# A change to a kernel

A Trainium2 kernel in Tile. Each change is traced through the code before it is run; then its result is given, and at the end why.

## The inputs

From the reference program:

~~~python
D_MODEL = 2048
BATCH = 1
SEQ = 256
DEPTH = 1
DEEPNORM_ALPHA = (2.0 * DEPTH) ** 0.25
DEEPNORM_BETA = (8.0 * DEPTH) ** -0.25
LN_EPS = 1e-5
RMS_EPS = 1e-6
ROPE_THETA = 10000.0
NEG_INF = -1e30
Q_BLOCK = 128
D_FF = 5632
FFN_RES_WEIGHT = 0.5
MLA_HEADS = 8
MLA_Q_RANK = 512
MLA_KV_RANK = 256
MLA_NOPE_DIM = 128
MLA_ROPE_DIM = 64
MLA_V_DIM = 128
NSA_HEADS = 8
NSA_KV_HEADS = 2
NSA_HEAD_DIM = 128
NSA_GROUP = NSA_HEADS // NSA_KV_HEADS
CMP_BLOCK = 32
CMP_STRIDE = 16
CMP_HIDDEN = 256
SEL_BLOCK = 64
SEL_TOPK = 16
WINDOW = 512
N_BRANCH = 3
FORCE_BONUS = 1e4
MIX_WIDTH = MLA_HEADS * MLA_V_DIM + NSA_HEADS * NSA_HEAD_DIM
NSA_KV_WIDTH = NSA_KV_HEADS * NSA_HEAD_DIM
IN_SIZES = (MLA_Q_RANK, MLA_KV_RANK, MLA_ROPE_DIM, NSA_HEADS * NSA_HEAD_DIM,
            NSA_KV_WIDTH, NSA_KV_WIDTH, NSA_KV_WIDTH, NSA_KV_WIDTH, NSA_KV_WIDTH, NSA_KV_WIDTH,
            N_BRANCH * NSA_HEADS)
IN_COLS = sum(IN_SIZES)
kernel_name = "hybrid_mla_nsa_macaron_deepnorm"
~~~

The reference program's inputs, by name, type and shape:

~~~text
x: float32 [1, 256, 2048]
ffn1_w_gate: float32 [1, 2048, 5632]
ffn1_w_up: float32 [1, 2048, 5632]
ffn1_w_down: float32 [1, 5632, 2048]
ln1_g: float32 [1, 2048]
ln1_b: float32 [1, 2048]
w_in: float32 [1, 2048, 3416]
mla_q_norm_g: float32 [1, 512]
mla_w_uq: float32 [1, 512, 1536]
mla_kv_norm_g: float32 [1, 256]
mla_w_ukv: float32 [1, 256, 2048]
nsa_gate_b: float32 [1, 24]
nsa_cmp_pe_k: float32 [1, 32, 128]
nsa_cmp_w1_k: float32 [1, 4096, 256]
nsa_cmp_w2_k: float32 [1, 256, 128]
nsa_cmp_pe_v: float32 [1, 32, 128]
nsa_cmp_w1_v: float32 [1, 4096, 256]
nsa_cmp_w2_v: float32 [1, 256, 128]
w_out: float32 [1, 2048, 2048]
ln2_g: float32 [1, 2048]
ln2_b: float32 [1, 2048]
ffn2_w_gate: float32 [1, 2048, 5632]
ffn2_w_up: float32 [1, 2048, 5632]
ffn2_w_down: float32 [1, 5632, 2048]
ln3_g: float32 [1, 2048]
ln3_b: float32 [1, 2048]
~~~

## The kernel

This version passes the check below. Parts that the changes do not touch are left out, as marked.

~~~python
import math
from contextlib import ExitStack
import numpy as np
import concourse.bass as bass
import concourse.tile as tile
from concourse import mybir
from concourse._compat import with_exitstack
from concourse.masks import make_identity
F32 = mybir.dt.float32
F32R = mybir.dt.float32r
AF = mybir.ActivationFunctionType
OP = mybir.AluOpType
AX = mybir.AxisListType
PSUM = bass.MemoryType.PSUM
P = 128
D = 2048
S = 256
NT = S // P
FF = 5632
KD = D // P
NCH = 512
ALPHA = 2.0 ** 0.25
LN_EPS = 1e-5
RMS_EPS = 1e-6
NEG = -1e30
HD = 128
QR, KVR, RD = 512, 256, 64
NCMP = 15
CB, CS = 32, 16
O_CKV, O_KR, O_Q, O_KC, O_KS, O_KW, O_G = 512, 768, 832, 1856, 2368, 2880, 3392
KT = 2
HEAD, SPARE = 8, 2
NM = 8
NW = 9
GATE, GATE7 = (0, 1, 2, 3, 4, 5, 6, 7), (2, 4, 5)
UP, UP7 = (0, 1, 3, 2, 4, 6, 5, 7), (1, 2, 4, 5)
LATE = (0, 3, 1, 6, 2, 4, 5, 7)
DOWN, DOWN7 = (4, 0, 1, 5, 2, 3, 6, 7), (0, 1, 2, 3)
FIRST = ("kn", "km", "lm", "ln")
DFF, DLAST, DTR, DEV, DLN, DSM = 4, 2, 7, 2, 4, 4
@with_exitstack
def layer(ctx: ExitStack, tc: tile.TileContext, a: dict, out: bass.AP):
    nc = tc.nc
    PE, V, A, G = nc.tensor, nc.vector, nc.scalar, nc.gpsimd
    const = ctx.enter_context(tc.tile_pool(name="const", bufs=1))
    rawp = ctx.enter_context(tc.tile_pool(name="rawp", bufs=5))
    sump = ctx.enter_context(tc.tile_pool(name="sump", bufs=3))
    hip = ctx.enter_context(tc.tile_pool(name="hip", bufs=6))
    lop = ctx.enter_context(tc.tile_pool(name="lop", bufs=6))
    tp = ctx.enter_context(tc.tile_pool(name="tp", bufs=16))
    work = ctx.enter_context(tc.tile_pool(name="work", bufs=2))
    att = ctx.enter_context(tc.tile_pool(name="att", bufs=1))
    stat = ctx.enter_context(tc.tile_pool(name="stat", bufs=3))
    bank = ctx.enter_context(tc.tile_pool(name="bank", bufs=8, space=PSUM))
    f = lambda t: t.bitcast(F32)
    W = {n: (a.get(n), (k // P) // KT, w) for n, (k, w) in _CHUNKS.items()}
    W2 = {n: (a[n + "_2"], (FF if "down" in n else D) // P // KT) for n in _PAIRED}
    def am(dt=F32):
        return att.tile([P, 8, P], dt, name="m", bufs=NM)
    def am2(dt=F32):
        m = am(dt)
        return m[:, 0:4, :], m[:, 4:8, :]
    def wk(shape):
        w = work.tile([P, NCH], F32, name="w", bufs=NW)
        if len(shape) == 3:
            return w[:, :shape[1] * shape[2]].rearrange("p (a b) -> p a b", a=shape[1])
        return w
    def bcast(src, n):
        return bass.AP(tensor=src.tensor, offset=src.offset, ap=[[0, P], [1, n]])
    def split(hi, lo, src):
        A.copy(hi, src)
        V.tensor_tensor(lo, src, f(hi), op=OP.subtract)
    def mm3(ps, x, wh, wl, first, last):
        xh, xl = x
        PE.matmul(ps, xh, wh, start=first, stop=False)
        PE.matmul(ps, xh, wl, start=False, stop=False)
        PE.matmul(ps, xl, wh, start=False, stop=last)
    lanes, now, flags, held = {}, [0], {}, [False]
    def until(*names):
        while any(n not in flags or flags[n] > now[0] for n in names):
            yield 1
    def flag(*name):
        flags[name] = now[0] + DEV
    def spawn(gen, lane=None):
        lanes.setdefault(lane if lane is not None else object(), []).append([now[0], gen])
    def steps():
        for q in list(lanes):
            while lanes[q] and lanes[q][0][0] <= now[0]:
                d = next(lanes[q][0][1], None)
                if d is not None:
                    lanes[q][0][0] = now[0] + d
                else:
                    lanes[q].pop(0)
                    if lanes[q]:
                        lanes[q][0][0] = now[0]
            if not lanes[q]:
                del lanes[q]
    def tick(n):
        for _ in range(n):
            now[0] += 1
            steps()
    def drain(*which):
        while any(q in lanes for q in which) if which else lanes:
            tick(1)
    turn = [0]
    def new_raw():
        turn[0] += 1
        return (sump if turn[0] % 8 >= 5 else rawp).tile([P, KT, NCH], F32, name="sum" if turn[0] % 8 >= 5 else "raw")
    ahead = {}
    def load(w, c, pc, spare=False):
        if (id(w), c, pc[0]) in ahead:
            return ahead.pop((id(w), c, pc[0]))
        ap, pairs, n = w[:3]
        paired = len(w) > 3
        k0, kn = pc[0], len(pc)
        assert pc == list(range(k0, k0 + kn)) and k0 // KT == pc[-1] // KT
        r0 = (c * pairs + k0 // KT) * P
        raw = new_raw()
        order = list(range(kn))
        if paired:
            r0 = (c // 2 * pairs + k0 // KT) * P
            src = w[3][r0:r0 + P].rearrange("p (i j n) -> p i j n", i=2, j=2)[:, :, c % 2, :]
            if c % 2:
                order = order[::-1]
            if kn < KT:
                at = k0 % KT if c % 2 == 0 else 1 - k0 % KT
                src = src[:, at:at + 1]
            nc.sync.dma_start(raw[:, :kn, :n], src)
        else:
            nc.sync.dma_start(raw[:, :kn, :n], ap[r0:r0 + P].rearrange("p (k n) -> p k n", k=KT)[:, k0 % KT:k0 % KT + kn])
        if spare:
            out = []
            for j in range(kn):
                hi, lo = (m.rearrange("p a b -> p (a b)")[:, :n] for m in am2(F32R))
                split(hi, lo, raw[:, j, :n])
                out.append((hi, lo))
            return [out[j] for j in order]
        hi = hip.tile([P, KT, NCH], F32R, name="whi")
        lo = lop.tile([P, KT, NCH], F32R, name="wlo")
        split(hi[:, :kn, :n], lo[:, :kn, :n], raw[:, :kn, :n])
        return [(hi[:, j, :n], lo[:, j, :n]) for j in order]
    def new_bank():
        return bank.tile([P, NCH], F32, name="bank")
    def gemm(x, w, c, ks, finish, head=0, tail=0, spare=0, first=KT, each=None, nxt=None):
        n = w[2]
        ps = [new_bank()[:, :n] for _ in range(NT)]
        pcs, i = [], 0
        while i < len(ks):
            step = first if i < KT else KT
            pcs.append(ks[i:i + step])
            i += step
        def go(t, pc, wp):
            for k, (hi, lo) in zip(pc, wp):
                mm3(ps[t], x(k, t), hi, lo, k == ks[0], k == ks[-1])
        mid = [pcs[i:i + 1] for i in range(head, len(pcs) - tail)]
        at = 0
        for r in ([pcs[:head]] if head else []) + mid + ([pcs[len(pcs) - tail:]] if tail else []):
            end = r[-1] is pcs[-1]
            held = []
            for pc in r:
                held.append((pc, load(w, c, pc, at == 0 and len(held) < spare)))
                go(0, *held[-1])
                if len(r) > 1:
                    tick(1)
            if end:
                if nxt:
                    ahead[id(nxt[0]), nxt[1], nxt[2]] = load(nxt[0], nxt[1], [nxt[2] + j for j in range(KT)])
                finish(0, ps[0])
            for h in held:
                go(1, *h)
                if len(r) > 1:
                    tick(1)
            if end:
                finish(1, ps[1])
            if len(r) == 1:
                tick(2)
            if each:
                each(at)
            at += 1
    def gemm2(x, xs, kps, seven, w, cp, finish, each=None, head=0, pre=None):
        src, pairs = W2[w]
        B, todo = {}, []
        s_at = [n for n, i in enumerate(kps) if i in seven]
        for i in kps:
            k, l = 2 * i, 2 * i + 1
            if i in seven:
                todo.append((i, [("p1", (k, 0), "kn"), ((0, 1), 3, "lm"), ((0, 0), (l, 0), "ln"), ("p5", 0, "t1"),
                                 ("p7", 2, "t3"), ("p6", 1, "t2"), ((1, 0), (l, 1), "t4")]))
            else:
                ops = {"kn": (k, 0), "lm": (l, 1), "ln": (l, 0), "km": (k, 1)}
                todo.append((i, [((t, ops[name][1]), (ops[name][0], t), name)
                                 for name in (FIRST if pre and not todo else ops) for t in range(NT)]))
        first, last = {}, {}
        for i, ops in todo:
            for o, op in enumerate(ops):
                first.setdefault(op[0], (i, o))
                last[op[0]] = (i, o)
        rest, heads = {}, []
        def weights(at, i):
            rows = src[(cp * pairs + i) * P:(cp * pairs + i + 1) * P]
            new = (lambda: rawp.tile([P, KT, NCH], F32, name="raw")) if seven else new_raw
            a_, b_ = new(), new()
            wt = {}
            def new_parts():
                if head and at == 0:
                    return [am(F32R).rearrange("p (k a) b -> p k (a b)", k=KT) for _ in range(2)]
                return hip.tile([P, KT, NCH], F32R, name="whi"), lop.tile([P, KT, NCH], F32R, name="wlo")
            def parts(v, names):
                n = len(names)
                hi, lw = new_parts()
                split(hi[:, :n], lw[:, :n], v[:, :n])
                for j in range(n):
                    wt[names[j]] = (hi[:, j], lw[:, j])
# ... lines 214 to 229 left out
            if i in seven:
                t13, t24 = (sump.tile([P, KT, NCH], F32, name="sum") for _ in range(2))
# ... lines 232 to 238 left out
        def mul(i, o, b, xp, name, wt):
            if b not in B:
                B[b] = new_bank()
            xp = sl(xs[i], xp) if isinstance(xp, int) else x(*xp)
            mm3(B[b], xp, *wt[name], first[b] == (i, o), last[b] == (i, o))
        for at, (i, ops) in enumerate(todo):
# ... lines 245 to 247 left out
            if at < head:
# ... lines 249 to 253 left out
                heads.append((i, ops, wt))
                if at == head - 1:
                    for i, ops, wt in heads:
                        for o, (b, xp, name) in enumerate(ops):
# ... lines 258 to 262 left out
            for o, (b, xp, name) in enumerate(ops):
                mul(i, o, b, xp, name, wt)
                if o == 3:
                    tick(1)
            if s_at and at == s_at[-1]:
                p1, q, u, z = (wk([P, NCH]) for _ in range(4))
                A.copy(p1, B["p1"])
                V.tensor_tensor(q, B["p6"], p1, op=OP.add)
                V.tensor_tensor(u, B["p7"], q, op=OP.add)
                V.tensor_tensor(q, B["p5"], q, op=OP.subtract)
                V.tensor_tensor(z, B["p5"], u, op=OP.subtract)
                rest = {(0, 0): p1, (0, 1): q, (1, 0): u, (1, 1): z}
            held[0] = bool(s_at) and s_at[0] - 1 <= at <= s_at[-1]
            tick(1)
            if each:
                each(at)
        for b in [(t, j) for t in range(NT) for j in range(2)]:
            if rest:
                V.tensor_tensor(rest[b], B[b], rest[b], op=OP.add)
            finish(*b, rest.get(b, B[b]))
    def new_T():
        return (tp.tile([P, 4, P], F32R, name="thi"), tp.tile([P, 4, P], F32R, name="tlo"))
    def sl(pair, j):
        return pair[0][:, j, :], pair[1][:, j, :]
    ident = const.tile([P, P], F32, name="ident")
    make_identity(nc, ident)
    y = [const.tile([P, D], F32, name=f"y{t}") for t in range(NT)]
    xT = {(kc, t): None for kc in range(4) for t in range(NT)}
    def sums(v):
        x11, x12, x21, x22 = v
        s = wk([P, 4, P])
        V.tensor_tensor(s[:, 0], x21, x22, op=OP.subtract)
        V.tensor_tensor(s[:, 1], s[:, 0], x11, op=OP.subtract)
        V.tensor_tensor(s[:, 2], x11, x21, op=OP.subtract)
        V.tensor_tensor(s[:, 3], s[:, 1], x12, op=OP.add)
        return s
    def parts(s):
        hl = am2(F32R)
        split(*hl, s)
        return hl
    xs0 = {}
    def load_x(k, n=2):
        raw = new_raw()[:, 0, :].rearrange("p (k n) -> p k n", k=KT)
        nc.sync.dma_start(raw[:, :n, :], a["xT"][k // KT * P:(k // KT + 1) * P, k % KT * S:(k % KT + n) * S]
                          .rearrange("p (k n) -> p k n", n=S))
        for t in range(NT):
            if k % 4 == 0:
                xT[k // 4, t] = new_T()
            hi, lo = xT[k // 4, t]
            j = k % 4
            split(hi[:, j:j + n, :], lo[:, j:j + n, :], raw[:, :n, t * P:(t + 1) * P])
        if k // KT in UP7:
            xs0[k // KT] = parts(sums([raw[:, j, t * P:(t + 1) * P] for t in range(NT) for j in range(2)]))
    def load_consts():
        c = {}
        kept = sum(w for n, w in _PACK if n[:2] != "w2")
        pack = const.tile([P, kept], F32, name="pack")
        nc.sync.dma_start(pack, a["pack"][:, :kept])
        at = 0
# ... lines 322 to 326 left out
        c["gate_b"] = const.tile([P, 24], F32, name="gate_b")
        G.dma_start(c["gate_b"], bcast(a["nsa_gate_b"], 24))
        z = const.tile([P, S], F32, name="cmask")
# ... lines 330 to 333 left out
        one = const.tile([P, NT, NCMP], F32, name="vmask")
        G.memset(one, 1.0)
        zero = const.tile([P, NT, NCMP], F32, name="nmask")
# ... lines 337 to 341 left out
        mh = const.tile([P, 1], F32, name="mhalf")
        G.memset(mh, -0.5)
        c["mhalf"] = mh
        return c
    def ffn(name, x, xs, done, begin=None, after=None, late=()):
        wg, wu, wd = (W[name + n] + (W2[name + n][0],) for n in ("_w_gate", "_w_up", "_w_down"))
        groups = [[0, 1, 2, 3], [4, 5, 6, 7], [8, 9, 10]]
        late = list(late)
        hT, hS, hs, sg = {}, {}, {}, {}
        def trans(cs, ready, want=()):
            for c in cs:
                v, sums_too = [], c in want
# ... lines 354 to 371 left out
        def gate(c0):
            def fin(t, j, r):
                A.activation(r, r, AF.Silu)
                sg[c0 + j, t] = r
            if c0:
                gemm2(x, xs, GATE, GATE7, name + "_w_gate", c0 // 2, fin)
                return
            def first(t, j, ps):
                sg[j, t] = wk([P, NCH])
                A.activation(sg[j, t], ps, AF.Silu)
            def rest(at):
                if begin and at == 7:
                    cst.update(load_consts())
# ... lines 385 to 388 left out
        def up(c0):
            def fin(t, j, r):
                hs[c0 + j, t] = sg[c0 + j, t]
                V.tensor_tensor(hs[c0 + j, t], r, sg[c0 + j, t], op=OP.mult)
            gemm2(x, xs, LATE if c0 in (4, 8) else UP, UP7, name + "_w_up", c0 // 2, fin, each=after if c0 == 0 else None)
            spawn(trans((c0, c0 + 1), now[0] + DFF, (0, 1, 4, 5, 9)), "T")
        def last():
            def fin(t, j, r):
                if j == 0:
                    A.activation(r, r, AF.Silu)
# ... lines 399 to 402 left out
            spawn(trans((10,), now[0] + DLAST), "T")
        def down(gi):
            grp = groups[gi]
            ks = list(range(grp[0] * 4, (grp[-1] + 1) * 4))
            xh = lambda k, t: sl(hT[k // 4, t], k % 4)
            def fin(t, n, ps):
                yc = y[t][:, n * NCH:(n + 1) * NCH]
                if gi == 0:
# ... lines 411 to 430 left out
    def rstd_of(v, eps):
        r = stat.tile([P, 1], F32, name="rstd")
        V.tensor_scalar(r, v, eps, None, op0=OP.add)
        G.tensor_tensor(r, r, cst["mhalf"], op=OP.pow)
        return r
    def ln_stats(t, n):
        if n == 0:
            st[t] = stat.tile([P, 4, 6], F32, name=f"bn{t}", bufs=1)
        V.bn_stats(st[t][:, n, :], y[t][:, n * NCH:(n + 1) * NCH])
    def norm_T(src, gcol, bcol, dst, k0):
        pt = new_bank().rearrange("p (a b) -> p a b", a=4)
        nj = src.shape[1] // P
        for j in range(nj):
            PE.transpose(pt[:, j, :], src[:, j * P:(j + 1) * P], ident)
        v = wk([P, 4, P])
        for j in range(nj):
            k = k0 + j
            if bcol is None:
                V.tensor_scalar(v[:, j, :], pt[:, j, :], gcol[:, k:k + 1], None, op0=OP.mult)
            elif j % 2:
                A.activation(v[:, j, :], pt[:, j, :], AF.Identity, bias=bcol[:, k:k + 1], scale=gcol[:, k:k + 1])
            else:
                V.tensor_scalar(v[:, j, :], pt[:, j, :], gcol[:, k:k + 1], bcol[:, k:k + 1], op0=OP.mult, op1=OP.add)
        split(dst[0][:, :nj, :], dst[1][:, :nj, :], v[:, :nj, :])
        return v
    def ln_rows(t, eps):
        mv = stat.tile([P, 2], F32, name="mv")
        V.bn_aggr(mv, st[t].rearrange("p a b -> p (a b)"))
        return mv[:, 0:1], rstd_of(mv[:, 1:2], eps)
    def ln(t, name, eps, x, xs=None):
        yc = [y[t][:, n * NCH:(n + 1) * NCH] for n in range(4)]
        with tc.high_priority():
            mu, r = ln_rows(t, eps)
            mr = stat.tile([P, 1], F32, name="mr")
            V.scalar_tensor_tensor(mr, mu, -1.0, r, op0=OP.mult, op1=OP.mult)
            for n in range(4):
                if n % 2 == 0:
                    V.tensor_scalar(yc[n], yc[n], mu, r, op0=OP.subtract, op1=OP.mult)
                else:
                    A.activation(yc[n], yc[n], AF.Identity, bias=mr, scale=r)
        yield DLN
        for n in range(4):
            x[n, t] = new_T()
            v = norm_T(yc[n], cst[name + "_g"], cst[name + "_b"], x[n, t], 4 * n)
            for j in range(2):
                if xs is not None and 2 * n + j in UP7:
                    xs.setdefault(2 * n + j, []).extend(v[:, 2 * j + i, :] for i in range(2))
            yield 1
    def ln_res(name, n):
        g, b = wk([P, NCH]), wk([P, NCH])
        G.dma_start(g, bcast(a[name + "_g"][0, n * NCH:(n + 1) * NCH], NCH))
        G.dma_start(b, bcast(a[name + "_b"][0, n * NCH:(n + 1) * NCH], NCH))
        for t in range(NT):
            yc = y[t][:, n * NCH:(n + 1) * NCH]
            V.tensor_tensor(yc, yc, g, op=OP.mult)
            V.tensor_tensor(yc, yc, b, op=OP.add)
    def ln_out(t, eps, gb):
        mu, r = ln_rows(t, eps)
        for n in range(4):
            cs = slice(n * NCH, (n + 1) * NCH)
            yc = y[t][:, cs]
            V.scalar_tensor_tensor(yc, yc, mu, gb[n][0], op0=OP.subtract, op1=OP.mult)
            V.scalar_tensor_tensor(yc, yc, r, gb[n][1], op0=OP.mult, op1=OP.add)
            nc.sync.dma_start(out[t * P:(t + 1) * P, cs], yc)
    cst = {}
    def begin(i):
        load_x(max(1, 2 * i), 2 if i else 1)
    def load_y(i):
        t, n = i // 4, i % 4
        nc.sync.dma_start(y[t][:, n * NCH:(n + 1) * NCH], a["x"][t * P:(t + 1) * P, n * NCH:(n + 1) * NCH])
    w0, ps0 = wk([P, NCH]), new_bank()
    V.memset(w0, 0.0)
    for _ in range(2):
        PE.matmul(ps0, w0[:, :P], w0, start=True, stop=True)
    load_x(0, 1)
    x1 = {}
    def done1(t, n):
        ln_stats(t, n)
        if n == 3:
            spawn(ln(t, "ln1", 4 * LN_EPS, x1))
            steps()
    ffn("ffn1", lambda k, t: sl(xT[k // 4, t], k % 4), xs0, done1, begin=begin, after=load_y)
    w_in = W["w_in"]
    xin = lambda k, t: sl(x1[k // 4, t], k % 4)
    KALL = list(range(KD))
    def rope(dst, ps, cos, sin, h, d):
        hf = d // 2
        u = wk([P, 4, HD])
        uv = u.rearrange("p a b -> p (a b)")[:, :h * d].rearrange("p (h d) -> p h d", h=h)
        cb = cos[:, None, :].broadcast_to([P, h, d])
        sb = sin[:, None, :].broadcast_to([P, h, d])
        V.tensor_tensor(dst, ps, cb, op=OP.mult)
        V.tensor_tensor(uv[:, :, :hf], ps[:, :, hf:], sb[:, :, :hf], op=OP.mult)
        V.tensor_tensor(uv[:, :, hf:], ps[:, :, :hf], sb[:, :, hf:], op=OP.mult)
        V.tensor_tensor(dst, dst, uv, op=OP.add)
    def rms(ps, n):
        junk = wk([P, NCH])
        ss = stat.tile([P, 1], F32, name="ss")
        A.activation(junk[:, :n], ps, AF.Square, accum_out=ss)
        v = stat.tile([P, 1], F32, name="ms")
        V.tensor_scalar(v, ss, 1.0 / n, None, op0=OP.mult)
        r = rstd_of(v, RMS_EPS)
        o = wk([P, NCH])
        V.tensor_scalar(o[:, :n], ps, r, None, op0=OP.mult)
        return o[:, :n]
    cq, ckv = {}, {}
    krT = att.tile([P, 2, NT, P], F32, name="krT")
    gates = att.tile([P, NT, 24], F32, name="gates")
    def fin_a(t, ps):
        def go():
            o = rms(ps, QR)
            yield DTR
            cq[t] = new_T()
            norm_T(o, cst["mla_q_norm_g"], None, cq[t], 0)
        spawn(go())
        steps()
    def fin_b(t, ps):
        def go():
            o = rms(ps[:, :KVR], KVR)
            kr = wk([P, 2, P])
            V.memset(kr, 0.0)
            rope(kr[:, 0:1, :RD], ps[:, KVR:KVR + RD].rearrange("p (h d) -> p h d", h=1), cst["cos64"][:, t, :],
                 cst["sin64"][:, t, :], 1, RD)
            V.tensor_copy(kr[:, 1, RD:], kr[:, 0, :RD])
            z = stat.tile([P, 24], F32, name="gz")
            V.tensor_tensor(z, ps[:, KVR + RD:KVR + RD + 24], cst["gate_b"], op=OP.add)
            A.activation(z, z, AF.Exp, scale=-1.0)
            V.tensor_scalar(z, z, 1.0, None, op0=OP.add)
            V.reciprocal(gates[:, t, :], z)
            yield DTR
            ckv[t] = new_T()
            norm_T(o, cst["mla_kv_norm_g"], None, ckv[t], 0)
            pt = new_bank().rearrange("p (a b) -> p a b", a=4)
            for j in range(2):
                PE.transpose(pt[:, j, :], kr[:, j, :], ident)
            A.copy(krT[:, :, t, :], pt[:, 0:2, :])
        spawn(go())
        steps()
    uq, ukv = W["mla_w_uq"], W["mla_w_ukv"]
    gemm(xin, w_in, 0, KALL, fin_a, head=HEAD, spare=SPARE, nxt=(W["w_in_b"], 0, 0))
    gemm(xin, W["w_in_b"], 0, KALL, fin_b, nxt=(w_in, 3, 0))
    def flat(t, h):
        return t.rearrange("p a b -> p (a b)").rearrange("p (h s) -> p h s", h=h)
    kcT, vcT = (flat(m, 2) for m in am2())
    def fin_c(t, ps):
        def go():
            kt = wk([P, 4, HD])
            pv = ps.rearrange("p (h d) -> p h d", h=4)
            rope(kt[:, 0:2, :], pv[:, 0:2, :], cst["cos128"][:, t, :], cst["sin128"][:, t, :], 2, HD)
            A.copy(kt[:, 2:4, :], pv[:, 2:4, :])
            yield DTR
            pt = new_bank().rearrange("p (a b) -> p a b", a=4)
            for j in range(4):
                PE.transpose(pt[:, j, :], kt[:, j, :], ident)
            A.copy(kcT[:, :, t * P:(t + 1) * P], pt[:, 0:2, :])
            A.copy(vcT[:, :, t * P:(t + 1) * P], pt[:, 2:4, :])
            flag("c", t)
        spawn(go())
        steps()
    gemm(xin, w_in, 3, KALL, fin_c, nxt=(uq, 2, 0))
    mix = {}
    def softmax(s, K, valid, gate, nh):
        mx = stat.tile([P, 4], F32, name="mx")
        V.tensor_reduce(mx[:, :nh], s, axis=AX.X, op=OP.max, negate=True)
        sm = stat.tile([P, 4], F32, name="sm")
        for h in range(nh):
            if valid is None:
                A.activation(s[:, h, :], s[:, h, :], AF.Exp, bias=mx[:, h:h + 1], accum_out=sm[:, h:h + 1])
            else:
                A.activation(s[:, h, :], s[:, h, :], AF.Exp, bias=mx[:, h:h + 1])
        if valid is not None:
            V.tensor_tensor(s, s, valid[:, None, :].broadcast_to([P, nh, K]), op=OP.mult)
            V.tensor_reduce(sm[:, :nh], s, axis=AX.X, op=OP.add)
        rs = stat.tile([P, 4], F32, name="rs")
        V.tensor_scalar(rs[:, :nh], sm[:, :nh], 1e-30, None, op0=OP.max)
        V.reciprocal(rs[:, :nh], rs[:, :nh])
        if gate is not None:
            V.tensor_tensor(rs[:, :nh], rs[:, :nh], gate, op=OP.mult)
        if K > P:
            for h in range(nh):
                A.mul(s[:, h, :], s[:, h, :], rs[:, h:h + 1])
        else:
            V.tensor_tensor(s, s, rs[:, :nh, None].broadcast_to([P, nh, K]), op=OP.mult)
    def causal(ps, t, nh, scale, gate):
        K = (t + 1) * P
# ... lines 616 to 624 left out
        for b in range(t + 1):
            for h in range(nh):
                PE.transpose(pv[:, b, h, :], sv[:, h, b * P:(b + 1) * P], ident)
        pT = wk([P, NCH])
        A.copy(pT[:, :nh * K], pt[:, :nh * K])
        yield DEV
        return pT[:, :nh * K].rearrange("p (b h q) -> p b h q", b=t + 1, h=nh)
    MSC = float((HD + RD) ** -0.5)
    NSC = float(HD ** -0.5)
    qrT = []
    def fin_qr(t, ps):
        def go():
            qt = wk([P, NCH])
            qv = qt.rearrange("p (h d) -> p h d", d=RD)
            rope(qv, ps.rearrange("p (h d) -> p h d", d=RD), cst["cos64"][:, t, :], cst["sin64"][:, t, :], 8, RD)
            yield DTR
            pt = new_bank().rearrange("p (a b) -> p a b", a=4)
            for j in range(4):
                PE.transpose(pt[:, j, :], qt[:, j * P:(j + 1) * P], ident)
            A.copy(qrT[t], pt)
            flag("mr", t)
        spawn(go(), f"mlar{t}")
        steps()
    def mla_proj(g, nxt):
        qnT, knT, vm = (am2() for _ in range(3))
        knT = [k.rearrange("p (h t) q -> p h t q", h=2) for k in knT]
        def fin_q(t, ps):
            def go():
                qt = wk([P, 4, HD])
                A.copy(qt, ps.rearrange("p (h d) -> p h d", h=4))
                yield DTR
                pt = new_bank().rearrange("p (a b) -> p a b", a=4)
                for j in range(4):
                    PE.transpose(pt[:, j, :], qt[:, j, :], ident)
                A.copy(qnT[t], pt)
                flag("mq", g, t)
            spawn(go(), f"mla{g}q{t}")
            steps()
        def fin_kv(hp):
            def fin(t, ps):
                def go():
                    pv = ps.rearrange("p (h d) -> p h d", h=2)
                    kt = wk([P, 2, HD])
                    A.copy(kt, pv[:, :, 0:HD])
                    A.copy(vm[t][:, 2 * hp:2 * hp + 2, :], pv[:, :, HD:])
                    yield DTR
                    pt = new_bank().rearrange("p (a b) -> p a b", a=4)
                    for j in range(2):
                        PE.transpose(pt[:, j, :], kt[:, j, :], ident)
                    A.copy(knT[hp][:, :, t, :], pt[:, 0:2, :])
                    flag("mk", g, hp, t)
                spawn(go(), f"mla{g}k{hp}{t}")
                steps()
            return fin
        gemm(lambda k, t: sl(cq[t], k), uq, g, list(range(4)), fin_q, nxt=(ukv, 2 * g, 0))
        for hp in range(2):
            gemm(lambda k, t: sl(ckv[t], k), ukv, 2 * g + hp, list(range(2)), fin_kv(hp),
                 nxt=nxt if hp else (ukv, 2 * g + 1, 0))
        return g, qnT, knT, vm
    def mla_att(g, qnT, knT, vm):
        def unit(t, h0, nh):
            K = (t + 1) * P
            yield from until(("mr", t), ("mq", g, t))
            for hp in range(h0 // 2, (h0 + nh) // 2):
                yield from until(*[("mk", g, hp, b) for b in range(t + 1)])
            ps = new_bank()
            for h in range(nh):
                hh = h0 + h
                o = ps[:, h * K:(h + 1) * K]
                PE.matmul(o, qnT[t][:, hh, :], knT[hh // 2][:, hh % 2].rearrange("p t q -> p (t q)")[:, :K], start=True,
                          stop=False)
                PE.matmul(o, qrT[t][:, 2 * g + hh // 2, :], krT[:, hh % 2].rearrange("p t q -> p (t q)")[:, :K],
                          start=False, stop=True)
            pT = yield from causal(ps[:, :nh * K], t, nh, MSC, None)
            po = new_bank().rearrange("p (a b) -> p a b", a=4)
            for h in range(nh):
                for b in range(t + 1):
                    PE.matmul(po[:, h, :], vm[b][:, h0 + h, :], pT[:, b, h, :], start=b == 0, stop=b == t)
            if (g, t) not in mix:
                mix[g, t] = new_T()
            split(mix[g, t][0][:, h0:h0 + nh, :], mix[g, t][1][:, h0:h0 + nh, :], po[:, :nh, :])
        for i, (t, h0, nh) in enumerate(((1, 0, 2), (1, 2, 2), (0, 0, 4))):
            spawn(unit(t, h0, nh), "AB"[i % 2])
    kT, vv = {}, {}
    def new_kv(n):
        k, v = am2()
        kT[n] = flat(k, 2)
        vv[n] = [v[:, 2 * t:2 * t + 2, :] for t in range(NT)]
    def fin_kv2(n):
        def fin(t, ps):
            def go():
                pv = ps.rearrange("p (h d) -> p h d", h=4)
                kt = wk([P, 4, HD])
                rope(kt[:, 0:2, :], pv[:, 0:2, :], cst["cos128"][:, t, :], cst["sin128"][:, t, :], 2, HD)
                A.copy(vv[n][t], pv[:, 2:4, :])
                yield DTR
                pt = new_bank().rearrange("p (a b) -> p a b", a=4)
                for j in range(2):
                    PE.transpose(pt[:, j, :], kt[:, j, :], ident)
                A.copy(kT[n][:, :, t * P:(t + 1) * P], pt[:, 0:2, :])
                flag(n, t)
            spawn(go(), f"kv{n}{t}")
            steps()
        return fin
    qTs = {}
    def q_proj(g, nxt):
        def fin(t, ps):
            def go():
                qt = wk([P, 4, HD])
                rope(qt, ps.rearrange("p (h d) -> p h d", h=4), cst["cos128"][:, t, :], cst["sin128"][:, t, :], 4, HD)
                yield DTR
                pt = new_bank().rearrange("p (a b) -> p a b", a=4)
                for j in range(4):
                    PE.transpose(pt[:, j, :], qt[:, j, :], ident)
                if t == 0:
                    qTs[g, 0], qTs[g, 1] = am2()
                A.copy(qTs[g, t], pt)
                flag("q", g, t)
            spawn(go(), f"q{g}{t}")
            steps()
        gemm(xin, w_in, 1 + g, KALL, fin, nxt=nxt)
    kcmpT = att.tile([P, 2, 16], F32, name="kcmpT")
    vcmp = att.tile([16, 2, HD], F32, name="vcmp")
    def compress(src, n):
        yield from until(("c", 0), ("c", 1))
        blk = [wk([P, NCH]).rearrange("p (l h i) -> p l h i", l=CS, h=2) for _ in range(2)]
        sv = src.rearrange("p h (i l) -> p l h i", l=CS)
        for o in range(2):
            pe = cst["pe_" + n][:, o * CS:(o + 1) * CS]
            V.memset(blk[o][:, :, :, NCMP:], 0.0)
            for h in range(2):
                V.tensor_tensor(blk[o][:, :, h, :NCMP], sv[:, :, h, o:o + NCMP],
                                pe[:, :, None].broadcast_to([P, CS, NCMP]), op=OP.add)
        yield 2
        pa = new_bank()
        w1 = a["nsa_cmp_w1_" + n]
        for l0 in range(0, CB, 4):
            raw = rawp.tile([P, KT, NCH], F32, name="raw")
            rv = raw.rearrange("p k n -> p (k n)").rearrange("p (l n) -> p l n", l=4)
            nc.sync.dma_start(rv, w1[l0 // 4 * P:(l0 // 4 + 1) * P].rearrange("p (l n) -> p l n", l=4))
            for j in range(4):
                l = l0 + j
                PE.matmul(pa[32 * j:32 * j + 32, :256], blk[l // CS][:, l % CS].rearrange("p h i -> p (h i)"),
                          rv[:, j, :], start=l0 == 0, stop=l0 + 4 == CB, tile_position=(0, 32 * j))
            yield 2
        hs, w2 = wk([P, NCH]), wk([P, 2, P])
        nc.sync.dma_start(w2.rearrange("p m d -> p (m d)"), cst["w2_" + n])
        A.copy(hs[:, :256], pa[:, :256])
        yield 4
        pt = new_bank().rearrange("p (a b) -> p a b", a=4)
        for m in range(2):
            PE.transpose(pt[:, m, :], hs[:, m * P:(m + 1) * P], ident)
        hid = att.tile([P, 2, 32], F32, name="hid", bufs=1)
        x = stat.tile([P, 2, 32], F32, name="gx", bufs=2)
        u = stat.tile([P, 2, 32], F32, name="gu", bufs=2)
        V.tensor_reduce(x, pt[:, 0:2, :].rearrange("p m (j c) -> p m c j", j=4), axis=AX.X, op=OP.add)
        V.tensor_tensor(u, x, x, op=OP.mult)
        V.tensor_tensor(u, u, x, op=OP.mult)
        V.scalar_tensor_tensor(u, u, 0.044715, x, op0=OP.mult, op1=OP.add)
        A.activation(u, u, AF.Tanh, scale=math.sqrt(2.0 / math.pi))
        V.tensor_scalar(u, u, 1.0, 0.5, op0=OP.add, op1=OP.mult)
        V.tensor_tensor(hid, u, x, op=OP.mult)
        yield 4
        po = new_bank().rearrange("p (a b) -> p a b", a=4)
        if n == "k":
            for m in range(2):
                PE.matmul(po[:, 0, :32], w2[:, m, :], hid[:, m, :], start=m == 0, stop=m == 1)
            V.tensor_copy(kcmpT.rearrange("p h i -> p (h i)"), po[:, 0, :32])
            flag("kcmp")
        else:
            for h in range(2):
                for m in range(2):
                    PE.matmul(po[:16, h, :], hid[:, m, h * 16:(h + 1) * 16], w2[:, m, :], start=m == 0, stop=m == 1)
            V.tensor_copy(vcmp, po[:16, 0:2, :])
            flag("vcmp")
    def nsa_att(g):
        pcTs = {}
        def cmp(t):
            yield from until(("q", g, t), ("kcmp",))
            qT = qTs[g, t]
            ps = new_bank().rearrange("p (a b) -> p a b", a=4)
            for h in range(4):
                PE.matmul(ps[:, h, :NCMP], qT[:, h, :], kcmpT[:, g, :NCMP], start=True, stop=True)
            pc = work.tile([P, 4, NCMP], F32, name="pc")
            V.scalar_tensor_tensor(pc, ps[:, :, :NCMP], NSC,
                                   cst["neg"][:, t, :][:, None, :].broadcast_to([P, 4, NCMP]), op0=OP.mult, op1=OP.add)
            softmax(pc, NCMP, cst["valid"][:, t, :], gates[:, t, 4 * g:4 * g + 4], 4)
            yield DSM
            pt = new_bank().rearrange("p (a b) -> p a b", a=4)
            for h in range(4):
                PE.transpose(pt[:NCMP, h, :], pc[:, h, :], ident)
            pcTs[t] = wk([P, 4, P])[:NCMP]
            V.tensor_copy(pcTs[t], pt[:NCMP])
            flag("pc", g, t)
        def unit(t, h0, nh):
            K = (t + 1) * P
            yield from until(("q", g, t), *[("sel", b) for b in range(t + 1)])
            qT = qTs[g, t]
            for bi, n in ((1, "sel"), (2, "win")):
                yield from until(*[(n, b) for b in range(t + 1)])
                ps = new_bank()
                for h in range(nh):
                    PE.matmul(ps[:, h * K:(h + 1) * K], qT[:, h0 + h, :], kT[n][:, g, :K], start=True, stop=True)
                gc = gates[:, t, bi * 8 + 4 * g + h0:bi * 8 + 4 * g + h0 + nh]
                pT = yield from causal(ps[:, :nh * K], t, nh, NSC, gc)
                if bi == 1:
                    yield from until(("pc", g, t), ("vcmp",))
                    po = new_bank().rearrange("p (a b) -> p a b", a=4)
                    pov = po[:, :nh, :].rearrange("p h q -> p (h q)")
                    PE.matmul(pov, vcmp[:NCMP, g, :], pcTs[t][:, h0:h0 + nh, :].rearrange("p h q -> p (h q)"), start=True,
                              stop=False)
                for b in range(t + 1):
                    PE.matmul(pov, vv[n][b][:, g, :], pT[:, b].rearrange("p h q -> p (h q)"), start=False,
                              stop=bi == 2 and b == t)
            if (2 + g, t) not in mix:
                mix[2 + g, t] = new_T()
            split(mix[2 + g, t][0][:, h0:h0 + nh, :], mix[2 + g, t][1][:, h0:h0 + nh, :], po[:, :nh, :])
        spawn(cmp(0), "A")
        spawn(cmp(1), "B")
        for i, (t, h0, nh) in enumerate(((0, 0, 4), (1, 0, 2), (1, 2, 2))):
            spawn(unit(t, h0, nh), "AB"[(g + i) % 2])
    def mixer(k, t):
        return sl(mix[k // 4, t], k % 4)
    def out_fin(t, ps, n, first):
        cs = slice(n * NCH, (n + 1) * NCH)
        if first:
            V.scalar_tensor_tensor(y[t][:, cs], y[t][:, cs], ALPHA, ps, op0=OP.mult, op1=OP.add)
        else:
            V.tensor_tensor(y[t][:, cs], ps, y[t][:, cs], op=OP.add)
    def out_proj(ks, ns, first):
        for n in ns:
            gemm(mixer, W["w_out"], n, ks, lambda t, ps: out_fin(t, ps, n, first))
    x2, xs2 = {}, {}
    def out_last(ks, ns):
        held = {}
        for t in range(NT):
            for n in ns:
                ps = new_bank()
                if t == 0:
                    held[n] = [(ks[i:i + KT], load(W["w_out"], n, ks[i:i + KT])) for i in range(0, len(ks), KT)]
                for pc, wp in held[n]:
                    for k, (hi, lo) in zip(pc, wp):
                        mm3(ps, mixer(k, t), hi, lo, k == ks[0], k == ks[-1])
                    tick(1)
                out_fin(t, ps, n, False)
                ln_stats(t, n)
            spawn(ln(t, "ln2", LN_EPS, x2, xs2))
            steps()
    qrT += am2()
    gemm(lambda k, t: sl(cq[t], k), uq, 2, list(range(4)), fin_qr, nxt=(uq, 0, 0))
    mla_att(*mla_proj(0, (w_in, 4, 0)))
    spawn(compress(kcT, "k"), "C")
    spawn(compress(vcT, "v"), "C")
    new_kv("sel")
    gemm(xin, w_in, 4, KALL, fin_kv2("sel"), each=lambda i: ln_res("ln1", i // 2) if i % 2 else None,
         nxt=(w_in, 1, 0))
    q_proj(0, (uq, 1, 0))
    mla_att(*mla_proj(1, (w_in, 5, 0)))
    new_kv("win")
    gemm(xin, w_in, 5, KALL, fin_kv2("win"), nxt=(w_in, 2, 0))
    nsa_att(0)
    q_proj(1, (W["w_out"], 0, 0))
    nsa_att(1)
    out_proj(list(range(8)), range(4), True)
    out_proj(list(range(8, 12)), range(4), False)
    drain()
    for n in range(1):
        gemm(mixer, W["w_out"], n, list(range(12, 16)),
             lambda t, ps: (out_fin(t, ps, n, False), ln_stats(t, n)))
    out_last(list(range(12, 16)), (1, 2, 3))
    gb3 = []
    def done3(t, n):
        ln_stats(t, n)
        if n == 3:
            if t == 0:
                for m in range(4):
                    gt = rawp.tile([P, KT, NCH], F32, name="raw") if m < 3 else None
                    g, b = (gt[:, 0, :], gt[:, 1, :]) if m < 3 else (wk([P, NCH]), wk([P, NCH]))
                    nc.sync.dma_start(g, bcast(a["ln3_g"][0, m * NCH:(m + 1) * NCH], NCH))
                    nc.sync.dma_start(b, bcast(a["ln3_b"][0, m * NCH:(m + 1) * NCH], NCH))
                    gb3.append((g, b))
            ln_out(t, 4 * LN_EPS, gb3)
    def sum2(i):
        xs2[i] = parts(sums(xs2[i]))
    ffn("ffn2", lambda k, t: sl(x2[k // 4, t], k % 4), xs2, done3,
        late=[lambda i=i: sum2(i) for i in UP7] + [lambda n=n: ln_res("ln2", n) for n in range(4)])
    drain()
def _rope_tables(d):
    half = d // 2
    inv = np.float32(10000.0) ** (-np.arange(half, dtype=np.float32) * np.float32(2.0 / d))
    ang = np.arange(S, dtype=np.float32)[:, None] * inv.astype(np.float32)[None, :]
    c, s = np.cos(ang).astype(np.float32), np.sin(ang).astype(np.float32)
    return np.concatenate([c, c], 1), np.concatenate([-s, s], 1)
_PACK = (("cos128", 256), ("sin128", 256), ("cos64", 128), ("sin64", 128), ("ln1_g", 16), ("ln1_b", 16), ("ln2_g", 16),
         ("ln2_b", 16), ("mla_q_norm_g", 4), ("mla_kv_norm_g", 2), ("pe_k", 32), ("pe_v", 32), ("w2_k", 256), ("w2_v", 256))
_CHUNKS = {"w_in": (D, NCH), "w_in_b": (D, 344), "mla_w_uq": (QR, NCH), "mla_w_ukv": (KVR, NCH), "w_out": (D, NCH)}
for _n in ("ffn1", "ffn2"):
    _CHUNKS.update({f"{_n}_w_gate": (D, NCH), f"{_n}_w_up": (D, NCH), f"{_n}_w_down": (FF, NCH), f"{_n}_gu": (D, NCH)})
_PAIRED = {f"{_n}_{_s}": _m for _n in ("ffn1", "ffn2")
           for _s, _m in (("w_gate", 10), ("w_up", 10), ("w_down", 4), ("gu", 2))}
def kernel(**inputs):
    import concourse.bacc as bacc
    from concourse.bass_utils import run_bass_kernel_spmd
    arr = {k: np.ascontiguousarray(v) for k, v in inputs.items()}
    w = arr["w_in"]
    cols = {"w_in": [(0, O_CKV), (O_Q, O_G)], "w_in_b": [(O_CKV, O_Q), (O_G, O_G + 24)]}
    arr.update({n: np.concatenate([w[:, :, i:j] for i, j in c], 2) for n, c in cols.items()})
    uq = arr["mla_w_uq"].reshape(1, QR, 8, HD + RD)
    arr["mla_w_uq"] = np.concatenate([uq[..., :HD].reshape(1, QR, -1), uq[..., HD:].reshape(1, QR, -1)], 2)
    for n in ("ffn1", "ffn2"):
        arr[n + "_gu"] = np.concatenate([arr[f"{n}_w_{s}"][:, :, 10 * NCH:] for s in ("gate", "up")], 2)
    for n, (k, c) in _CHUNKS.items():
        v = arr[n][0].reshape(k // (KT * P), KT, P, -1, c)
        v = v.transpose(3, 0, 2, 1, 4)
        if n in _PAIRED:
            m = _PAIRED[n]
            u = v[:m].reshape(m // 2, 2, -1, P, KT, c).transpose(0, 2, 3, 4, 1, 5)
            u = np.stack([u[..., 0, 0, :], u[..., 1, 1, :], u[..., 1, 0, :], u[..., 0, 1, :]], 3)
            arr[n + "_2"] = np.ascontiguousarray(u).reshape(-1, 2 * KT * c)
            del arr[n]
        else:
            arr[n] = np.ascontiguousarray(v).reshape(-1, KT * c)
    for n in ("k", "v"):
        v = arr[f"nsa_cmp_w1_{n}"].reshape(CB // 4, 4, P, 256)
        arr[f"nsa_cmp_w1_{n}"] = np.ascontiguousarray(v.transpose(0, 2, 1, 3)).reshape(-1, 4 * 256)
    x = arr["x"][0]
    arr["x"] = x
    arr["xT"] = np.ascontiguousarray(x.T.reshape(-1, KT, P, S).transpose(0, 2, 1, 3)).reshape(-1, KT * S)
    tab = {n: v for d in (HD, RD) for n, v in zip((f"cos{d}", f"sin{d}"), _rope_tables(d))}
    def by_partition(n):
        if n[:2] == "pe":
            return arr.pop("nsa_cmp_" + n)[0].T
        v = tab[n] if n in tab else arr.pop("nsa_cmp_" + n)[0] if n[:2] == "w2" else arr[n].reshape(-1, 1)
        return v.reshape(-1, P, v.shape[1]).transpose(1, 0, 2).reshape(P, -1)
    arr["pack"] = np.ascontiguousarray(np.concatenate([by_partition(n) for n, _ in _PACK], 1))
    for n in ("mla_q_norm_g", "mla_kv_norm_g"):
        del arr[n]
    nc = bacc.Bacc("TRN2", target_bir_lowering=False, num_devices=1, dynamic_dma_scratch_size=2048)
    aps, maps = {}, {}
    for n, v in arr.items():
        maps[f"in_{n}"] = v
        aps[n] = nc.dram_tensor(f"in_{n}", v.shape, mybir.dt.from_np(v.dtype), kind="ExternalInput").ap()
    o = nc.dram_tensor("out_0", (S, D), F32, kind="ExternalOutput").ap()
    with tile.TileContext(nc) as tc:
        with tc.manual_schedule(engines={mybir.EngineType.PE, mybir.EngineType.SP}):
            layer(tc, aps, o)
    r = run_bass_kernel_spmd(nc, [maps], core_ids=[0])
    return r.results[0]["out_0"].reshape(1, S, D)
~~~

## The check

Each version is built for the chip and then run in the instruction-level simulator with its race detector on. The run must end, and the outputs must be finite and agree with the reference within bounds. A version can fail by a data race, a semaphore race, a deadlock, NaN or inf, wrong values, a read of memory that it has not written, or a refusal by the build. The simulator fills memory that was never written with NaN and refuses most reads of bytes that still belong to an earlier tile. Tile gives a tile its slot at its first write; tiles of one tag take their slots in the order in which the code first writes them, while other ready work may be reordered; a deadlock over slots is found when the kernel is built.

## Change 1, to the kernel above

~~~diff
--- before.py
+++ after.py
@@ -29,13 +29,14 @@
 CB, CS = 32, 16
 O_CKV, O_KR, O_Q, O_KC, O_KS, O_KW, O_G = 512, 768, 832, 1856, 2368, 2880, 3392
 KT = 2
-HEAD, SPARE = 8, 2
 NM = 8
 NW = 9
 GATE, GATE7 = (0, 1, 2, 3, 4, 5, 6, 7), (2, 4, 5)
 UP, UP7 = (0, 1, 3, 2, 4, 6, 5, 7), (1, 2, 4, 5)
 LATE = (0, 3, 1, 6, 2, 4, 5, 7)
 DOWN, DOWN7 = (4, 0, 1, 5, 2, 3, 6, 7), (0, 1, 2, 3)
+WIN, WIN7 = (0, 1, 2, 3, 4, 6, 5, 7), (4, 5)
+WOUT, WOUT7 = (0, 1, 3, 2), (1, 2)
 FIRST = ("kn", "km", "lm", "ln")
 DFF, DLAST, DTR, DEV, DLN, DSM = 4, 2, 7, 2, 4, 4
 @with_exitstack
@@ -54,7 +55,7 @@
     bank = ctx.enter_context(tc.tile_pool(name="bank", bufs=8, space=PSUM))
     f = lambda t: t.bitcast(F32)
     W = {n: (a.get(n), (k // P) // KT, w) for n, (k, w) in _CHUNKS.items()}
-    W2 = {n: (a[n + "_2"], (FF if "down" in n else D) // P // KT) for n in _PAIRED}
+    W2 = {n: (a[n + "_2"], _CHUNKS[n][0] // P // KT) for n in _PAIRED}
     def am(dt=F32):
         return att.tile([P, 8, P], dt, name="m", bufs=NM)
     def am2(dt=F32):
@@ -177,7 +178,7 @@
             if each:
                 each(at)
             at += 1
-    def gemm2(x, xs, kps, seven, w, cp, finish, each=None, head=0, pre=None):
+    def gemm2(x, xs, kps, seven, w, cp, finish, each=None, head=0, pre=None, nxt=None):
         src, pairs = W2[w]
         B, todo = {}, []
         s_at = [n for n, i in enumerate(kps) if i in seven]
@@ -276,6 +277,8 @@
             tick(1)
             if each:
                 each(at)
+        if nxt:
+            ahead[id(nxt[0]), nxt[1], nxt[2]] = load(nxt[0], nxt[1], [nxt[2] + j for j in range(KT)])
         for b in [(t, j) for t in range(NT) for j in range(2)]:
             if rest:
                 V.tensor_tensor(rest[b], B[b], rest[b], op=OP.add)
@@ -457,7 +460,7 @@
         mv = stat.tile([P, 2], F32, name="mv")
         V.bn_aggr(mv, st[t].rearrange("p a b -> p (a b)"))
         return mv[:, 0:1], rstd_of(mv[:, 1:2], eps)
-    def ln(t, name, eps, x, xs=None):
+    def ln(t, name, eps, x, xs, want, now_too):
         yc = [y[t][:, n * NCH:(n + 1) * NCH] for n in range(4)]
         with tc.high_priority():
             mu, r = ln_rows(t, eps)
@@ -473,8 +476,11 @@
             x[n, t] = new_T()
             v = norm_T(yc[n], cst[name + "_g"], cst[name + "_b"], x[n, t], 4 * n)
             for j in range(2):
-                if xs is not None and 2 * n + j in UP7:
-                    xs.setdefault(2 * n + j, []).extend(v[:, 2 * j + i, :] for i in range(2))
+                if 2 * n + j in want:
+                    u = xs.setdefault(2 * n + j, [])
+                    u.extend(v[:, 2 * j + i, :] for i in range(2))
+                    if now_too and len(u) == 4:
+                        xs[2 * n + j] = parts(sums(u))
             yield 1
     def ln_res(name, n):
         g, b = wk([P, NCH]), wk([P, NCH])
@@ -503,11 +509,11 @@
     for _ in range(2):
         PE.matmul(ps0, w0[:, :P], w0, start=True, stop=True)
     load_x(0, 1)
-    x1 = {}
+    x1, xs1 = {}, {}
     def done1(t, n):
         ln_stats(t, n)
         if n == 3:
-            spawn(ln(t, "ln1", 4 * LN_EPS, x1))
+            spawn(ln(t, "ln1", 4 * LN_EPS, x1, xs1, WIN7, True))
             steps()
     ffn("ffn1", lambda k, t: sl(xT[k // 4, t], k % 4), xs0, done1, begin=begin, after=load_y)
     w_in = W["w_in"]
@@ -567,8 +573,6 @@
         spawn(go())
         steps()
     uq, ukv = W["mla_w_uq"], W["mla_w_ukv"]
-    gemm(xin, w_in, 0, KALL, fin_a, head=HEAD, spare=SPARE, nxt=(W["w_in_b"], 0, 0))
-    gemm(xin, W["w_in_b"], 0, KALL, fin_b, nxt=(w_in, 3, 0))
     def flat(t, h):
         return t.rearrange("p a b -> p (a b)").rearrange("p (h s) -> p h s", h=h)
     kcT, vcT = (flat(m, 2) for m in am2())
@@ -587,7 +591,9 @@
             flag("c", t)
         spawn(go())
         steps()
-    gemm(xin, w_in, 3, KALL, fin_c, nxt=(uq, 2, 0))
+    gemm2(xin, xs1, WIN, WIN7, "w_in_a", 0, lambda t, j, r: (fin_c if j else fin_a)(t, r), head=4,
+          nxt=(W["w_in_b"], 0, 0))
+    gemm(xin, W["w_in_b"], 0, KALL, fin_b, nxt=(w_in, 2, 0))
     mix = {}
     def softmax(s, K, valid, gate, nh):
         mx = stat.tile([P, 4], F32, name="mx")
@@ -646,7 +652,9 @@
         spawn(go(), f"mlar{t}")
         steps()
     def mla_proj(g, nxt):
-        qnT, knT, vm = (am2() for _ in range(3))
+        qnT, knT = (am2() for _ in range(2))
+        m = am() if g == 0 else sump.tile([P, KT, NCH], F32, name="sum").rearrange("p k (a b) -> p (k a) b", b=P)
+        vm = m[:, 0:4, :], m[:, 4:8, :]
         knT = [k.rearrange("p (h t) q -> p h t q", h=2) for k in knT]
         def fin_q(t, ps):
             def go():
@@ -742,7 +750,7 @@
                 flag("q", g, t)
             spawn(go(), f"q{g}{t}")
             steps()
-        gemm(xin, w_in, 1 + g, KALL, fin, nxt=nxt)
+        gemm(xin, w_in, g, KALL, fin, nxt=nxt)
     kcmpT = att.tile([P, 2, 16], F32, name="kcmpT")
     vcmp = att.tile([16, 2, HD], F32, name="vcmp")
     def compress(src, n):
@@ -851,47 +859,58 @@
             V.scalar_tensor_tensor(y[t][:, cs], y[t][:, cs], ALPHA, ps, op0=OP.mult, op1=OP.add)
         else:
             V.tensor_tensor(y[t][:, cs], ps, y[t][:, cs], op=OP.add)
-    def out_proj(ks, ns, first):
-        for n in ns:
-            gemm(mixer, W["w_out"], n, ks, lambda t, ps: out_fin(t, ps, n, first))
-    x2, xs2 = {}, {}
-    def out_last(ks, ns):
+    x2, xs2, xs3 = {}, {}, {}
+    late_mix = lambda k, t: mixer(k + 8, t)
+    def mix_sums(i):
+        v = []
+        for t in range(NT):
+            hi, lo = mix[2 + i // KT, t]
+            u = wk([P, 2, P])
+            js = slice(i % KT * KT, (i % KT + 1) * KT)
+            V.tensor_tensor(u, f(hi[:, js, :]), f(lo[:, js, :]), op=OP.add)
+            v += [u[:, j] for j in range(KT)]
+        xs3[i] = parts(sums(v))
+    def out_last(w, ks):
         held = {}
         for t in range(NT):
-            for n in ns:
+            for n in range(2):
                 ps = new_bank()
                 if t == 0:
-                    held[n] = [(ks[i:i + KT], load(W["w_out"], n, ks[i:i + KT])) for i in range(0, len(ks), KT)]
+                    held[n] = [(ks[i:i + KT], load(w, n, ks[i:i + KT], n == 1 and i >= 4)) for i in range(0, len(ks), KT)]
                 for pc, wp in held[n]:
                     for k, (hi, lo) in zip(pc, wp):
-                        mm3(ps, mixer(k, t), hi, lo, k == ks[0], k == ks[-1])
+                        mm3(ps, late_mix(k, t), hi, lo, k == ks[0], k == ks[-1])
                     tick(1)
-                out_fin(t, ps, n, False)
-                ln_stats(t, n)
-            spawn(ln(t, "ln2", LN_EPS, x2, xs2))
+                out_fin(t, ps, 2 + n, False)
+                ln_stats(t, 2 + n)
+            spawn(ln(t, "ln2", LN_EPS, x2, xs2, UP7, False))
             steps()
     qrT += am2()
-    gemm(lambda k, t: sl(cq[t], k), uq, 2, list(range(4)), fin_qr, nxt=(uq, 0, 0))
-    mla_att(*mla_proj(0, (w_in, 4, 0)))
     spawn(compress(kcT, "k"), "C")
     spawn(compress(vcT, "v"), "C")
     new_kv("sel")
-    gemm(xin, w_in, 4, KALL, fin_kv2("sel"), each=lambda i: ln_res("ln1", i // 2) if i % 2 else None,
-         nxt=(w_in, 1, 0))
+    gemm(xin, w_in, 2, KALL, fin_kv2("sel"), each=lambda i: ln_res("ln1", i // 2) if i % 2 else None, nxt=(uq, 2, 0))
+    gemm(lambda k, t: sl(cq[t], k), uq, 2, list(range(4)), fin_qr, nxt=(uq, 0, 0))
+    mla_att(*mla_proj(0, (w_in, 0, 0)))
     q_proj(0, (uq, 1, 0))
-    mla_att(*mla_proj(1, (w_in, 5, 0)))
+    mla_att(*mla_proj(1, (w_in, 3, 0)))
     new_kv("win")
-    gemm(xin, w_in, 5, KALL, fin_kv2("win"), nxt=(w_in, 2, 0))
+    gemm(xin, w_in, 3, KALL, fin_kv2("win"), nxt=(w_in, 1, 0))
     nsa_att(0)
     q_proj(1, (W["w_out"], 0, 0))
     nsa_att(1)
-    out_proj(list(range(8)), range(4), True)
-    out_proj(list(range(8, 12)), range(4), False)
-    drain()
-    for n in range(1):
-        gemm(mixer, W["w_out"], n, list(range(12, 16)),
-             lambda t, ps: (out_fin(t, ps, n, False), ln_stats(t, n)))
-    out_last(list(range(12, 16)), (1, 2, 3))
+    for n in range(4):
+        gemm(mixer, W["w_out"], n, list(range(8)), lambda t, ps: out_fin(t, ps, n, True),
+             each=lambda i: mix_sums(1) if n == 3 and i == 2 else None)
+    def mixed(at):
+        if at == 0:
+            drain()
+            mix_sums(2)
+    def fin_o(t, n, r):
+        out_fin(t, r, n, False)
+        ln_stats(t, n)
+    gemm2(late_mix, xs3, WOUT, WOUT7, "w_out_a", 0, fin_o, each=mixed)
+    out_last(W["w_out_b"], list(range(8)))
     gb3 = []
     def done3(t, n):
         ln_stats(t, n)
@@ -917,18 +936,23 @@
     return np.concatenate([c, c], 1), np.concatenate([-s, s], 1)
 _PACK = (("cos128", 256), ("sin128", 256), ("cos64", 128), ("sin64", 128), ("ln1_g", 16), ("ln1_b", 16), ("ln2_g", 16),
          ("ln2_b", 16), ("mla_q_norm_g", 4), ("mla_kv_norm_g", 2), ("pe_k", 32), ("pe_v", 32), ("w2_k", 256), ("w2_v", 256))
-_CHUNKS = {"w_in": (D, NCH), "w_in_b": (D, 344), "mla_w_uq": (QR, NCH), "mla_w_ukv": (KVR, NCH), "w_out": (D, NCH)}
+_CHUNKS = {"w_in": (D, NCH), "w_in_b": (D, 344), "mla_w_uq": (QR, NCH), "mla_w_ukv": (KVR, NCH), "w_out": (D // 2, NCH),
+           "w_in_a": (D, NCH), "w_out_a": (D // 2, NCH), "w_out_b": (D // 2, NCH)}
 for _n in ("ffn1", "ffn2"):
     _CHUNKS.update({f"{_n}_w_gate": (D, NCH), f"{_n}_w_up": (D, NCH), f"{_n}_w_down": (FF, NCH), f"{_n}_gu": (D, NCH)})
 _PAIRED = {f"{_n}_{_s}": _m for _n in ("ffn1", "ffn2")
-           for _s, _m in (("w_gate", 10), ("w_up", 10), ("w_down", 4), ("gu", 2))}
+           for _s, _m in (("w_gate", 10), ("w_up", 10), ("w_down", 4), ("gu", 2))} | {"w_in_a": 2, "w_out_a": 2}
 def kernel(**inputs):
     import concourse.bacc as bacc
     from concourse.bass_utils import run_bass_kernel_spmd
     arr = {k: np.ascontiguousarray(v) for k, v in inputs.items()}
     w = arr["w_in"]
-    cols = {"w_in": [(0, O_CKV), (O_Q, O_G)], "w_in_b": [(O_CKV, O_Q), (O_G, O_G + 24)]}
+    cols = {"w_in": [(O_Q, O_KC), (O_KS, O_G)], "w_in_a": [(0, O_CKV), (O_KC, O_KS)],
+            "w_in_b": [(O_CKV, O_Q), (O_G, O_G + 24)]}
     arr.update({n: np.concatenate([w[:, :, i:j] for i, j in c], 2) for n, c in cols.items()})
+    w = arr["w_out"]
+    h = D // 2
+    arr.update({"w_out": w[:, :h], "w_out_a": w[:, h:, :h], "w_out_b": w[:, h:, h:]})
     uq = arr["mla_w_uq"].reshape(1, QR, 8, HD + RD)
     arr["mla_w_uq"] = np.concatenate([uq[..., :HD].reshape(1, QR, -1), uq[..., HD:].reshape(1, QR, -1)], 2)
     for n in ("ffn1", "ffn2"):
~~~

### Trace

1. The diff, hunk by hunk.
- Constants: `HEAD, SPARE` go; `WIN7 = (4, 5)` and `WOUT7 = (1, 2)` name seven-product pairs.
- `W2`: the pair count comes from `_CHUNKS`.
- `gemm2`: gains `nxt`, a `load` (tags raw/sum, whi, wlo) before the finish loop.
- `ln`: gains `want`, `now_too`; `parts(sums(u))` takes a "w" and an "m" tile.
- `done1`: passes `xs1, WIN7, True`.
- `w_in` gemms: `fin_a` and `fin_c` move under `gemm2(..., head=4)`; `w_in_b` follows.
- `mla_proj`: `vm` for g=1 moves to tag "sum" (3 slots).
- `q_proj`: chunk `g`.
- `mix_sums` new; `out_last` holds two chunks of four pieces.
- Order: compress and "sel" come before MLA; `w_out` splits three ways.
- Host: new column and row cuts.

2. Indices. New `w_in` is columns 832..1856 and 2368..3392: chunks q0, q1, sel, win, matching 0, 1, 2, 3 in the calls. `w_in_a` is cq then kc/vc, so j=0 gives `fin_a`. The `nxt` chain runs w_in_b → (w_in,2) → (uq,2) → (uq,0) → ukv → (w_in,0) → (uq,1) → ukv → (w_in,3) → (w_in,1) → (w_out,0), and every prefetch is popped by the next gemm. `w_out` keeps rows 0..1023 (4 pairs, `ks` 0..7). `w_out_a` gives output chunks 0, 1; `w_out_b` gives `2 + n`. FFN pair counts remain 22 and 8. Nothing is off here.

3. Statistics. `ln_stats` allocates `st[t]` at `n == 0`; `fin_o` covers n=0, 1 and `out_last` n=2, 3, each after the last add into that chunk of `y`. `out_fin(..., True)` scales each chunk once, after `ln_res("ln1")`. Sound.

4. Is `xs1[4]` ready when `gemm2` reads it? `done1(0,3)` spawns `ln(0)` and steps it to `yield DLN`; `ln(1)` follows likewise. Each emits chunk n on its tick 4+n. Pairs 4, 5 belong to n=2, so `len(u) == 4` is reached about six ticks after the second spawn. Pair 4 sits at `at == 4`, after four head pairs. The ticks in the head path and the end of `ffn` are in the left-out lines 245–262 and 411–430. FFN2 meets the same timing through `late`. This stays open: a late sum would raise in Python.

5. Tag "m" (8 slots) through the mixer, by first write. The head weights (`head and at == 0`) take 2, `xs1` 2; all are read inside `gemm2` and die there. Then kcT/vcT (1), sel (2), vm0, qrT, qnT0, knT0 (6), qTs0 (7), qnT1 (8), knT1 (9). The ninth needs one release. `compress` now starts a full `w_in` gemm (16 ticks) ahead of the `uq` 2 gemm; compress k runs 2+16+4+4 = 26 ticks, and v copies `vcT` into `blk` at its start. MLA0 dies once its units finish during `q_proj(0)` (16 ticks) and `mla_proj(1)`. knT1 is written after `DTR` = 7 ticks, about 16+4+4+2+2+2+16+4+2+7 ticks after the compress spawn, so kcT/vcT is free by then. win and qTs1 reuse MLA0 slots. Moving vm1 out of "m" takes one tile off the count.

6. vm1 in "sum". It is written by `A.copy(vm[t]...)` in `fin_kv` and read by the MLA1 units during the following win gemm and at the start of `q_proj(1)`. Meanwhile `new_raw` sends turns 5, 6, 7 of each 8 to "sum". With one slot held, two rotate; each raw is released by its `split`, which needs only whi/wlo, freed by the gemm's matmuls. Tile allocates from the free pool, so the held slot is passed over, and with the other two rotating no cycle forms here. The view `p k (a b) -> p (k a) b` gives [P, 8, 128], F32, as `am()` did. First-write order on "sum": vm1 is created before the remaining uq/ukv loads but written after them in code, and code order of writes is what counts.

7. `mix_sums(1)` reads `mix[2 + 1 // 2, t]` = `mix[2, t]`, heads 2:4, which is late k 2, 3 = pair 1. `mix_sums(2)` reads `mix[3, t]` heads 0:2 = late k 4, 5 = pair 2. The order of `v` is (t0,j0), (t0,j1), (t1,j0), (t1,j1), as in `load_x`. Is `mix[2, t]` fully written in code by n=3, i=2? The old code read `mix[2]` after four `w_out` gemms of 8 ticks (32 ticks). Now the read comes after 24 + 6 = 30 ticks, plus the 16 of `q_proj(1)`. Lanes: nsa0 puts cmp(0), unit(0,0,4), unit(1,2,2) on A and cmp(1), unit(1,0,2) on B. Lane A costs DSM 4 plus four `causal` calls of roughly DSM + DEV = 6 (partly left out), about 30 ticks, after any MLA1 remainder and the wait for "win" (7+2 ticks). That fits in 46 with some margin; heads 2:4 of t=1 are the last unit of lane A, so this read is the tightest.

8. `gemm2` on `w_out_a`: at=0 is pair 0 (`mix[2]`), then `mixed(0)` drains and builds `xs3[2]`; at=1 is pair 1 with `xs3[1]`; pair 3 reads `mix[3]` after the drain. PSUM during the drain: pair 0 has opened four banks, p1, p5, p6, p7 not yet; the attention lanes need ps, pt, po on two lanes, at most po plus one each = 4. Total 8, exactly the pool. If `weights` prefetches for at=1 before the drain (lines 245–247 left out), those hold whi/wlo only. The fit is exact but closes.

9. Banks at the end of the `w_in_a` gemm2: four B plus four p banks; the p banks are read at `s_at[-1]`, and `fin_a`, `fin_c` receive SBUF `rest[b]`, so the B banks free on the add. `held[0]` guards transposes in `trans`; `ln` has finished by pair 4. "w" tiles (9): four `rest`; each `rms` takes junk and o, `fin_c` takes kt and u. After t=0: rest(1,0), rest(1,1), o0, kt0 live; after t=1: o0, kt0, o1, kt1. Peak about 7. During `ln1`, `v` of n=2 for t=0 is held until `sums`, which runs a few ticks later.

10. `out_last` holds weights across both t. n=0: 4 pieces in whi/wlo. n=1: i=0, 2 take slots 5 and 6; `i >= 4` uses `spare`, two "m" tiles per piece, 4 in all. Six of six whi slots, with no `nxt` outstanding from `gemm2`. After the drain "m" holds only `xs3`, dead after `gemm2`. Spare shape: `am2(F32R)` halves flatten to 512 columns. The count closes exactly.

11. Tag thi/tlo (16): x1 8, cq 2, ckv 2, mix[0] 2, then mix[1] 2 = 16 once cq/ckv remain; they die after `mla_proj(1)`. MLA0's mix is created during `q_proj(0)` and at the start of `mla_proj(1)` (14 live). `ln2(0)` allocates four while mix[2], mix[3] (4) live. Within bounds.

12. New operands: `V.tensor_tensor(u, f(hi), f(lo))` has two SBUF inputs from partition 0; `rope` and `rms` on SBUF input are legal. No new tags, no larger tiles and no higher `bufs`, so no growth in SBUF.

13. Weighing. No fault is certain on the printed lines. Possible ones, by order met: late `xs1` in the head path (left out), a slot deadlock in the reordered mixer, an early read in `mix_sums(1)`. The riskiest new access is that read of `mix[2, 1]`, closed by `n == 3 and i == 2` placing it 46 ticks after `nsa_att(0)`. The forecast is a pass, with a build deadlock the next likeliest.

Verdict before the run: it passes the check (chance of passing: 57 in 100).

### Result

The version passed the check. It also gave the right result on a Trainium2 chip.

## Why change 1 passed

A near version deadlocked:

~~~text
DeadlockException: Deadlock detected!
Tile whi_9427 (needed by I-9429, InstTensorCopy from kernel.py::72) is waiting for a slot of tag 'whi' (without tag= or offset=, a tile's tag is its name) of pool 'hip' (bufs=6); all of that tag's slots are held by whi_9364, whi_9370, whi_9376, whi_9382, whi_9415, whi_9421.
Tile sum_9711 (needed by I-9713, InstDMACopy from kernel.py::229) is waiting for a slot of tag 'sum' (without tag= or offset=, a tile's tag is its name) of pool 'sump' (bufs=3); all of that tag's slots are held by sum_9425, sum_9431, sum_9660.
If the tiles on a line above must be live at the same time, raise bufs= for their tag or give some of them another tag.
[cut]
~~~

From that version to this one:

~~~diff
--- before.py
+++ after.py
@@ -877,5 +877,5 @@
                 ps = new_bank()
                 if t == 0:
-                    held[n] = [(ks[i:i + KT], load(w, n, ks[i:i + KT])) for i in range(0, len(ks), KT)]
+                    held[n] = [(ks[i:i + KT], load(w, n, ks[i:i + KT], n == 1 and i >= 4)) for i in range(0, len(ks), KT)]
                 for pc, wp in held[n]:
                     for k, (hi, lo) in zip(pc, wp):
~~~

The tightest place is `out_last`. It loads weights only `if t == 0` and keeps them in `held[n]` for the second pass. With `ks` 0..7 and `KT = 2`, each chunk has 4 pieces, so 8 pieces stay live until the t=1 matmuls. Tags `whi` and `wlo` have `bufs=6`. The argument `n == 1 and i >= 4` sends the last two pieces down the `spare` path, which takes one `am2(F32R)` tile of tag "m" per k (4 tiles of 8) and leaves 6 pieces on 6 slots.

The near version lacks that argument. Its message shows `whi_9427` waiting on six holders, likely the four pieces of n=0 and the first two of n=1. The seventh `split` needs a release that comes only with t=1 matmuls, and the PE order that `manual_schedule` fixes puts those behind the t=0 matmuls that need the seventh piece. The waiting `sum_9711` is likely downstream: raw tiles whose splits are blocked keep their "sum" slots. The rule comes from the message: tiles of a tag that must be live together cannot exceed `bufs`. That deadlock arose at build, so nothing reached a chip. The old `out_last` held 3 chunks of 2 pieces, exactly 6. The chip run is the evidence for the chip.

The trace in hindsight. Step 10 decided it: six of six slots, two spare pieces; the near version's deadlock confirms the count. Step 13 ranked `mix_sums(1)` riskiest instead.

False in step 5: "about 16+4+4+2+2+2+16+4+2+7 ticks" (59). `fin_qr` 4, `mla_proj(0)` 4+2+2, so one 2 is extra; the first `ukv` gemm of `mla_proj(1)` calls `finish` before its `tick(2)`, so the last 2 drops too: 16+4+4+2+2+16+4+7 = 55. Step 5 also undercounts the head weights: each `new_parts` call at `at == 0` takes two "m" tiles and covers at most `KT` names, so a pair's four names need two calls, 4 tiles and not 2 (the calls are in left-out lines); with `xs1` that is 6 of 8. Step 7's "24 + 6 = 30 ticks" holds, since `each(2)` follows the third `tick(2)` of n=3, and so does 46.

Steps 4, 7 and 8 rested on left-out lines (`gemm2` head path, `ffn`, `causal`, `weights`). The pass settles their doubts: `xs1` arrives in time, `mix[2, 1]` is written before the read, and the slots suffice.

To carry over. When a change lengthens the weight pieces that a loop loads on its first pass and holds for a second, count the pieces live together against the tag's `bufs`, and check which of them a spare path moves to another tag.
